# A change to a kernel

A Trainium2 kernel in Tile. Each change is traced through the code before it is run; then its result is given, and at the end why.

## The inputs

From the reference program:

~~~python
D_MODEL = 1024
BATCH = 1
SEQ = 1024
DEPTH = 2
GRID_W = 64
CTX_LEN = 256
MIX_WIDTH = D_MODEL
F_GROUPS = 4
F_CH = MIX_WIDTH // 2 // F_GROUPS
F_WIDTH = F_GROUPS * F_CH
H_DIFF = 4
DH = MIX_WIDTH // 2 // H_DIFF // 2
DV = 2 * DH
QK_WIDTH = H_DIFF * 2 * DH
ATT_WIDTH = H_DIFF * DV
F0 = 0
Q0 = F0 + F_WIDTH
K0 = Q0 + QK_WIDTH
V0 = K0 + QK_WIDTH
G0 = V0 + ATT_WIDTH
EVEN_IN = G0 + MIX_WIDTH
CONV_WIDTH = MIX_WIDTH
CONV_K = 3
ODD_IN = 4 * CONV_WIDTH
N_EVEN = (DEPTH + 1) // 2
N_ODD = DEPTH // 2
ROPE_BASE = 10000.0
Q_BLOCK = 128
EPS = 1e-6
ATTN_SCALE = DH ** -0.5
DEPTH_2 = 1
D_RG = D_MODEL
RG_BLOCK_W = 256
RG_BLOCKS = D_RG // RG_BLOCK_W
CONV_W = 4
RG_C = 8.0
HG_EXPAND = 128
HG_HEADS = D_MODEL // HG_EXPAND
HG_DK = HG_EXPAND
HG_DV = D_MODEL // HG_HEADS
HG_CHUNK = 32
F_MIN = 1e-30
D_FF = 4 * D_MODEL
NORM_EPS = 1e-6
SPLIT_SIZES = (D_RG, D_RG, HG_HEADS * HG_DK, HG_HEADS * HG_DK, HG_HEADS * HG_DV, HG_HEADS * HG_DV, D_MODEL, D_MODEL)
def setup_inputs(seed=0):
    out = dict(first_inputs(seed))
    for name, value in second_inputs(seed + 1).items():
        if name != "x":
            out[name + "_2"] = value
    return out
def setup_inputs(seed=0):
    import zlib
    import numpy as np
    out = dict(_drawn_inputs(seed))
    spreads = {}
    factors = {'even_q_norm': 8.0,
     'even_k_norm': 8.0,
     'even_lambda_q1': 8.0,
     'even_lambda_q2': 3.228,
     'even_subln': 6.681,
     'norm_mix_2': 7.257,
     'b_r_2': 45.131,
     'b_i_2': 35.306,
     'hg_norm_2': 24.88,
     'norm_mlp_2': 18.59,
     'norm_final_2': 7.419,
     'conv_b_2': 6.322}
    for name, (base, spread) in spreads.items():
        noise = np.random.default_rng([zlib.crc32(name.encode()), seed]).standard_normal(out[name].shape)
        drawn = base * np.exp(spread * noise) if base else spread * noise
        out[name] = __import__('jax').numpy.asarray(drawn.astype(out[name].dtype))
    for name, factor in factors.items():
        out[name] = (out[name] * factor).astype(out[name].dtype)
    return out
~~~

## The kernel

This version passes the check below. Parts that the changes do not touch are left out, as marked.

~~~python
import math
from contextlib import ExitStack
import numpy as np
import concourse.bass as bass
import concourse.tile as tile
from concourse import mybir
from concourse._compat import with_exitstack
F32 = mybir.dt.float32
F32R = mybir.dt.float32r
U32 = mybir.dt.uint32
AF = mybir.ActivationFunctionType
ALU = mybir.AluOpType
AX = mybir.AxisListType
PSUM = bass.MemoryType.PSUM
DRAM = bass.MemoryType.DRAM
P = 128
N = 1024
HN = 512
NCTX = 256
NK = N + NCTX
KT = 8
EPS = 1e-6
F_MIN = 1e-30
LAM_INIT = 0.8 - 0.6 * math.exp(0.0)
_COLS = {}
_ncol = 0
for _n, _w in (
    ("norm_g", 16), ("ada_b", 48), ("odd_conv_w", 24), ("norm_mix", 8), ("conv_w", 32),
    ("conv_b", 8), ("b_r", 8), ("b_i", 8), ("lam", 8), ("lb", 8), ("norm_mlp", 8),
    ("norm_final", 8), ("hg_norm", 1), ("subln", 1), ("q_norm", 1), ("k_norm", 1),
):
# ... lines 32 to 38 stand in the diff
    dbg = dbg or {}
    V, A, G, TE, SY = nc.vector, nc.scalar, nc.gpsimd, nc.tensor, nc.sync
    def dump(name, ap):
        if name in dbg:
            SY.dma_start(out=dbg[name], in_=ap)
    const = ctx.enter_context(tc.tile_pool(name="const", bufs=1))
    dr = ctx.enter_context(tc.tile_pool(name="dr", bufs=1, space=DRAM))
    cols = const.tile([P, NCOL], F32, name="cols")
    SY.dma_start(out=cols, in_=t["cols"])
    def col(name, i=0, n=1):
        o = _COLS[name][0]
        return cols[:, o + i : o + i + n]
    ident = const.tile([P, P], F32, name="ident")
    SY.dma_start(out=ident, in_=t["ident"])
    ones = const.tile([P, P], F32, name="ones")
    G.memset(ones, 1.0)
    bones = const.tile([P, P], F32, name="bones")
    G.memset(bones, 0.0)
    G.memset(bones[0:64, 0:64], 1.0)
    G.memset(bones[64:128, 64:128], 1.0)
    epsc = const.tile([P, 1], F32, name="epsc")
    G.memset(epsc, EPS)
    onec = const.tile([P, 1], F32, name="onec")
# ... lines 62 to 71 stand in the diff
    fo_d = dr.tile([4, P, N], F32, name="fo_d")
    y_d = dr.tile([7, P, N], F32, name="y_d")
# ... lines 74 to 86 stand in the diff
        for i, (ah, al, bh, bl) in enumerate(pairs):
            TE.matmul(ps, ah, bh, start=(first and i == 0), stop=False)
            TE.matmul(ps, ah, bl, start=False, stop=False)
            TE.matmul(ps, al, bh, start=False, stop=(last and i == n - 1))
    def wx(w, X, half, k):
        wh, wl = w
        xh, xl = X[half]
        return wh[:, k * P : (k + 1) * P], wl[:, k * P : (k + 1) * P], xh[:, k, :], xl[:, k, :]
    def gemm(psp, w, X, half, tag="g"):
        ps = psp.tile([P, HN], F32, tag=tag, name="ps_" + tag)
        mm3(ps, [wx(w, X, half, k) for k in range(KT)])
        return ps
    def newton_rstd(ss, n, wk, w=HN, bufs=2):
        r0 = wk.tile([P, w], F32, tag="nr%d" % w, bufs=bufs, name="nr_r")
        A.activation(r0, ss, AF.Abs_reciprocal_sqrt, bias=epsc, scale=1.0 / n)
        v = wk.tile([P, w], F32, tag="nr%d" % w, bufs=bufs, name="nr_v")
        V.tensor_scalar(out=v, in0=ss, scalar1=1.0 / n, scalar2=EPS, op0=ALU.mult, op1=ALU.add)
        r = wk.tile([P, w], F32, tag="rr%d" % w, bufs=2, name="nr_o")
        A.activation(r, r0, AF.Square)
        V.tensor_tensor(out=r, in0=r, in1=v, op=ALU.mult)
        V.scalar_tensor_tensor(out=r, in0=r, scalar=-3.0, in1=r0, op0=ALU.add, op1=ALU.mult)
        return r
# ... lines 109 to 120 stand in the diff
    class Stats:
        def __init__(self, wk):
            self.wk, self.n, self.sqs = wk, 0, []
            self.acc = wk.tile([P, HN], F32, tag="acc", name="acc", bufs=2)
        def add(self, x):
            self.n += 1
            if self.n == 1:
                A.activation(self.acc, x, AF.Square)
                return
            sq = self.wk.tile([P, HN], F32, tag="sq", name="sq", bufs=2)
            A.activation(sq, x, AF.Square)
            if self.n < KT:
                G.tensor_tensor(out=self.acc, in0=self.acc, in1=sq, op=ALU.add)
            else:
                self.last = sq
        def rstd(self, psp, tag="g"):
# ... lines 137 to 141 left out
    def residual_gemm(wsrc, X, xprev, gate, xnew, psp, wk, store, after):
        st = [Stats(wk) for _ in range(2)]
        for grp in GROUPS:
            ws = [load_w(wsrc[m]) for m in grp]
            for half in range(2):
                cs = slice(half * HN, (half + 1) * HN)
# ... lines 148 to 159 left out
                if grp[-1] == KT - 1:
                    with tc.high_priority(offset=120):
                        after(half, st[half])
    adac = const.tile([P, 48], F32, name="adac")
    adax = const.tile([P, 16], F32, name="adax")
    s0 = const.tile([P, 8], F32, name="s0")
    s0c = const.tile([P, 8], F32, name="s0c")
    s1 = const.tile([P, 8], F32, name="s1")
    s2 = const.tile([P, 8], F32, name="s2")
    s3 = const.tile([P, 8], F32, name="s3")
    s4 = const.tile([P, 8], F32, name="s4")
    for s_, nm in ((s2, "norm_mix"), (s3, "norm_mlp"), (s4, "norm_final")):
        V.tensor_scalar(out=s_, in0=col(nm, 0, 8), scalar1=-0.5, scalar2=None, op0=ALU.mult)
    lamneg = const.tile([P, 1], F32, name="lamneg")
    qs = const.tile([P, 8, 4, 2], F32, name="qs")
    def scale_cols(dst, sc, g):
        V.tensor_scalar(out=dst, in0=sc, scalar1=-0.5, scalar2=-0.5, op0=ALU.mult, op1=ALU.add)
        V.tensor_tensor(out=dst, in0=dst, in1=g, op=ALU.mult)
# ... lines 178 to 246 stand in the diff
            lj = wk.tile([P, 64], F32, tag="lj", name="lj", bufs=1)
            for j in range(2):
                V.scalar_tensor_tensor(out=lj, in0=lq[:, 2 * j, :], scalar=1.0, in1=lq[:, 2 * j + 1, :],
                                       op0=ALU.mult, op1=ALU.mult, accum_out=lsum[:, j : j + 1])
            lexp = wk.tile([P, 2], F32, tag="lexp", name="lexp", bufs=1)
            A.activation(lexp, lsum, AF.Exp)
            V.tensor_tensor(out=lamneg, in0=lexp[:, 1:2], in1=lexp[:, 0:1], op=ALU.subtract)
            V.tensor_scalar(out=lamneg, in0=lamneg, scalar1=-LAM_INIT, scalar2=None, op0=ALU.add)
        dump("hh0", h[0][0].bitcast(F32))
        hcp = sa.enter_context(tc.tile_pool(name="hcp", bufs=1))
        hch = hcp.tile([P, KT, NCTX], F32R, name="hch")
        hcl = hcp.tile([P, KT, NCTX], F32R, name="hcl")
        with ExitStack() as sc_:
            wk = sc_.enter_context(tc.tile_pool(name="wkc0", bufs=2))
            V.tensor_tensor(out=adax, in0=adax, in1=col("ada_b", 0, 16), op=ALU.add)
            scale_cols(s0c, adax[:, 8:16], col("norm_g", 0, 8))
            xc = wk.tile([P, KT, NCTX], F32, tag="xc", name="xc", bufs=1)
            SY.dma_start(out=xc, in_=t["ctxT"].rearrange("k p n -> p k n"))
            ps = psp.tile([P, HN], F32, tag="g6", name="ps_nc")
            for k in range(KT):
                sq = wk.tile([P, HN], F32, tag="sq", name="sqc", bufs=3)
                A.activation(sq[:, :NCTX], xc[:, k, :], AF.Square)
                TE.matmul(ps[:, :NCTX], ones, sq[:, :NCTX], start=(k == 0), stop=(k == KT - 1))
            r = newton_rstd(ps[:, :NCTX], float(N), wk, NCTX)
            for k in range(KT):
                norm_tile(xc[:, k, :], r, s0c[:, k : k + 1], adax[:, k : k + 1], hch[:, k, :], hcl[:, k, :], wk)
        with ExitStack() as skq:
            wk = skq.enter_context(tc.tile_pool(name="wkk", bufs=2))
            ropec = wk.tile([P, N], F32, tag="ropec", name="ropec", bufs=1)
            ropes = wk.tile([P, N], F32, tag="ropes", name="ropes", bufs=1)
            SY.dma_start(out=ropec, in_=t["ropec"])
            SY.dma_start(out=ropes, in_=t["ropes"])
            def t2(name, dt=F32):
                return wk.tile([P, HN], dt, tag="t2", name=name, bufs=10)
            def gps(i):
                return "g%d" % (i % 4 + 2)
            def rope(ps, g, cs, dst):
                kg = t2("kg")
# ... lines 285 to 293 stand in the diff
                for half in range(2):
                    cs = slice(half * HN, (half + 1) * HN)
                    ps = gemm(psp, w, h, half, tag=gps(2 * hd + half))
                    sq = t2("qsq")
                    A.activation(sq, ps, AF.Square)
                    for b in range(4):
                        TE.matmul(psq[:, half * 4 + b, hd, :], sq[:, b * P : (b + 1) * P], bones[:, 0:128:64], start=True, stop=True)
                    qq = t2("qq")
# ... lines 302 to 309 stand in the diff
            for hd in range(4):
                w = load_w(wsrc[8 + hd])
                for o, n, half in ((0, HN, 0), (HN, HN, 1), (N, NCTX, None)):
                    if half is None:
                        ps = psp.tile([P, HN], F32, tag=gps(ip), name="ps_kc")
                        mm3(ps[:, :n], [(w[0][:, k * P : (k + 1) * P], w[1][:, k * P : (k + 1) * P], hch[:, k, :], hcl[:, k, :]) for k in range(KT)])
                    else:
                        ps = gemm(psp, w, h, half, tag=gps(ip))
                    ip += 1
                    sq = t2("ksq")
                    A.activation(sq[:, :n], ps[:, :n], AF.Square)
                    pn = psp.tile([P, HN], F32, tag="g%d" % (ip % 2), name="ps_kn")
                    TE.matmul(pn[:, :n], bones, sq[:, :n], start=True, stop=True)
                    r = newton_rstd(pn[:, :n], 64.0, wk, n)
                    kk = t2("kk")
                    if half is None:
                        A.activation(kk[:, :n], ps[:, :n], AF.Copy, scale=col("k_norm"))
                    else:
                        rope(ps, col("k_norm"), slice(half * HN, (half + 1) * HN), kk)
# ... lines 329 to 336 stand in the diff
            dftl = wf.tile([P, 4, 2, 256], F32R, name="dftl", bufs=1)
            for i in range(4):
                ds_ = wf.tile([P, HN], F32, tag="ds", name="ds_", bufs=1)
                SY.dma_start(out=ds_, in_=t["dft"][i])
                split(ds_, dfth[:, i].rearrange("p a b -> p (a b)"), dftl[:, i].rearrange("p a b -> p (a b)"))
            dc = wf.tile([P, 256], F32, tag="dc", name="dc", bufs=1)
            SY.dma_start(out=dc, in_=t["dchan"])
            alt = wf.tile([P, HN], F32, tag="alt", name="alt", bufs=1)
            SY.dma_start(out=alt, in_=t["alt"].broadcast_to([P, HN]))
            for g in range(4):
                u = U[g]
                ue = wf.tile([P, HN + 1], F32, tag="ue", name="ue", bufs=1)
                uo = wf.tile([P, HN], F32, tag="uo", name="uo", bufs=1)
                V.tensor_tensor(out=ue[:, 1:HN], in0=u[:, 1:HN], in1=u[:, N - 1 : HN : -1], op=ALU.add)
                A.activation(ue[:, 0 : HN + 1 : HN], u[:, 0 : HN + 1 : HN], AF.Copy)
                V.tensor_tensor(out=uo[:, 1:HN], in0=u[:, 1:HN], in1=u[:, N - 1 : HN : -1], op=ALU.subtract)
# ... lines 353 to 360 left out
                jk = wf.tile([P, HN], F32, tag="pp", name="jk2", bufs=1)
# ... lines 362 to 375 left out
                fo = wf.tile([P, N], F32, tag="fo", name="fo", bufs=1)
# ... lines 377 to 394 left out
            for n2 in range(2):
                ws = [load_w(t["w_ev"][2 * n2 + i]) for i in range(2)]
                for tt in range(10):
                    ps = psp.tile([P, HN], F32, tag="g%d" % (tt % 6), name="ps_v")
                    prs = []
                    for k in range(KT):
                        if tt >= 8:
                            lh, ll = hch[:, k, (tt - 8) * P : (tt - 7) * P], hcl[:, k, (tt - 8) * P : (tt - 7) * P]
                        else:
                            hf, o = divmod(tt * P, HN)
                            lh, ll = h[hf][0][:, k, o : o + P], h[hf][1][:, k, o : o + P]
                        c0 = (k % 4) * 256
                        prs.append((lh, ll, ws[k // 4][0][:, c0 : c0 + 256], ws[k // 4][1][:, c0 : c0 + 256]))
                    mm3(ps[:, :256], prs)
                    vh = wf.tile([P, 256], F32R, tag="t1", name="vh", bufs=4)
                    vl = wf.tile([P, 256], F32R, tag="t1", name="vl", bufs=4)
# ... lines 411 to 542 stand in the diff
    ph = ctx.enter_context(ExitStack())
    wn = ph.enter_context(tc.tile_pool(name="wn", bufs=2))
    e2b = ph.enter_context(tc.tile_pool(name="e2b", bufs=2))
    def e2at(name, dt=F32):
        return e2a.tile([P, KT, HN], dt, tag="e", name=name)
    def e2bt(name, dt=F32):
        return e2b.tile([P, KT, HN], dt, tag="e", name=name)
    def hpair(alloc, name):
        return alloc(name + "h", F32R), alloc(name + "l", F32R)
    x1 = [e2at("x1_%d" % i) for i in range(2)]
    h1 = []
    def after(half, st):
        r = st.rstd(psp, "c")
        hp = hpair(e2bt if half == 0 else e1t, "h1_%d" % half)
        for k in range(KT):
            norm_tile(x1[half][:, k, :], r, s1[:, k : k + 1], adac[:, 24 + k : 25 + k], hp[0][:, k, :], hp[1][:, k, :], wn)
# ... lines 559 to 562 left out
    with ExitStack() as sd:
        wd = sd.enter_context(tc.tile_pool(name="wkd", bufs=1))
        for ct in range(KT):
            wb = [load_w(t["w_oi"][s * 8 + ct]) for s in (1, 2)]
# ... lines 567 to 575 left out
            wb = [load_w(t["w_oi"][s * 8 + ct]) for s in (3, 0)]
            for half in range(2):
                pg = gemm(psp, wb[0], h1, half)
                pb = gemm(psp, wb[1], h1, half)
                sg = wk.tile([P, HN], F32, tag="t2", name="sgo", bufs=4)
# ... lines 581 to 603 left out
    with ExitStack() as sr:
# ... lines 605 to 611 left out
        A.activation(la, la, AF.Exp, scale=-1.0)
        V.tensor_scalar(out=lw, in0=la, scalar1=2.0, scalar2=None, op0=ALU.add)
        V.reciprocal(out=lw, in_=lw)
        V.tensor_tensor(out=lw, in0=la, in1=lw, op=ALU.mult)
        V.tensor_tensor(out=lz, in0=lw, in1=lw, op=ALU.mult)
# ... lines 617 to 620 left out
        V.scalar_tensor_tensor(out=lp, in0=lp, scalar=2.0, in1=lw, op0=ALU.mult, op1=ALU.mult)
        V.tensor_scalar(out=sp, in0=col("lam", 0, 8), scalar1=-1.0, scalar2=0.0, op0=ALU.mult, op1=ALU.max)
        V.tensor_tensor(out=sp, in0=sp, in1=lp, op=ALU.add)
        V.tensor_scalar(out=sp, in0=sp, scalar1=4.0, scalar2=None, op0=ALU.mult)
        for b in range(4):
# ... lines 626 to 650 left out
            for j in range(2):
                ct = 2 * b + j
                gts = []
                for gi, nm in ((0, "b_r"), (1, "b_i")):
                    gt = wr.tile([P, N], F32, tag="gt", name="gt", bufs=4)
                    for half in range(2):
                        cs = slice(half * HN, (half + 1) * HN)
                        ps = psp.tile([P, HN], F32, tag="c", name="ps_gt")
                        prs = []
                        for k in range(2):
                            c0 = ((gi * 2 + j) * 2 + k) * P
# ... lines 662 to 680 left out
                for half in range(2):
                    cs = slice(half * HN, (half + 1) * HN)
# ... lines 683 to 691 left out
    wh_ = hp_.enter_context(tc.tile_pool(name="wkh", bufs=1))
# ... lines 693 to 696 left out
    V.tensor_tensor(out=sm1, in0=col("lb", 0, 8), in1=col("lb", 0, 8), op=ALU.subtract)
    A.activation(sm1, sm1, AF.Exp)
    V.reciprocal(out=oml, in_=sm1)
    V.tensor_tensor(out=sm1, in0=sm1, in1=oml, op=ALU.mult)
    V.tensor_tensor(out=lb, in0=sm1, in1=sm1, op=ALU.subtract)
    V.tensor_scalar(out=lb, in0=lb, scalar1=0.0, scalar2=1.0, op0=ALU.max, op1=ALU.min)
    V.tensor_scalar(out=oml, in0=lb, scalar1=-1.0, scalar2=1.0, op0=ALU.mult, op1=ALU.add)
    V.tensor_scalar(out=hgc, in0=col("hg_norm"), scalar1=-0.5, scalar2=None, op0=ALU.mult)
    msk = wh_.tile([P, 5, 256], F32, name="msk")
    SY.dma_start(out=msk, in_=t["masks"])
# ... lines 707 to 710 left out
    for hd in range(8):
# ... lines 712 to 715 left out
        for half in range(2):
            cs = slice(half * HN, (half + 1) * HN)
# ... lines 718 to 724 left out
        for half in range(2):
            cs = slice(half * HN, (half + 1) * HN)
            ps = gemm(psp, w, h2, half)
            A.activation(qq[:, cs], ps, AF.Silu)
        if hd % 2 == 0:
            ws = [load_w(t["w_hv"][hd + i]) for i in range(2)]
# ... lines 731 to 738 left out
        vh = vt[:, :, (hd % 2) * P : (hd % 2) * P + P]
# ... lines 740 to 742 left out
        fe, fo = fv[:, :, 0], fv[:, :, 1]
        rf = wh_.tile([P, HN], F32, tag="rf", name="rf", bufs=1)
        V.reciprocal(out=rf, in_=fo)
        V.tensor_tensor(out=qv[:, :, 1], in0=qv[:, :, 1], in1=fo, op=ALU.mult)
        V.tensor_tensor(out=kv[:, :, 1], in0=kv[:, :, 1], in1=rf, op=ALU.mult)
        def diag_scores():
            ps = psp.tile([P, HN], F32, tag="c", name="ps_lv")
            pv = ps[:, :256].rearrange("p (c u) -> p c u", c=8)
# ... lines 751 to 757 left out
        ps = diag_scores()
        V.tensor_tensor(out=p32, in0=ps, in1=msk[:, 0, :], op=ALU.mult)
        T = wh_.tile([P, HN], F32, tag="T", name="T2", bufs=2)
        G.tensor_tensor(out=T, in0=fe, in1=fo, op=ALU.mult)
        V.tensor_tensor(out=qv, in0=qv, in1=fe.unsqueeze(2).broadcast_to([P, HN, 2]), op=ALU.mult)
        V.tensor_tensor(out=kv, in0=kv, in1=fo.unsqueeze(2).broadcast_to([P, HN, 2]), op=ALU.mult)
        Pm = Pb[0]
        b = 2
        for lev in range(6):
# ... lines 767 to 769 left out
            elif b == 32:
                ps = psp.tile([P, HN], F32, tag="c", name="ps_32")
                pv = ps[:, :256].rearrange("p (c u) -> p c u", c=8)
                for c in range(8):
                    for g in (0, 2):
                        s_ = c * P + g * 32
# ... lines 776 to 782 left out
            else:
                ps = psp.tile([P, HN], F32, tag="c", name="ps_64")
                pv = ps.rearrange("p (c u) -> p c u", c=8)
# ... lines 786 to 789 left out
            nb = N // (2 * b)
# ... lines 791 to 800 left out
        for c0 in (0, 4):
            cn = min(4, 7 - c0)
            pt = psp.tile([P, 4, P], F32, tag="c", name="ps_ke")
# ... lines 804 to 807 left out
        for c0 in (0, 4):
# ... lines 809 to 821 left out
        for half in range(2):
            po = psp.tile([P, 4, P], F32, tag="c", name="ps_ho")
# ... lines 824 to 829 left out
            if "o2" in dbg:
                od = wk.tile([P, HN], F32, tag="t2", name="od", bufs=4)
                V.tensor_copy(od, pof)
                SY.dma_start(out=dbg["o2"][hd][:, half * HN : (half + 1) * HN], in_=od)
            sq = wh_.tile([P, HN], F32, tag="sq", name="hsq", bufs=2)
            A.activation(sq, pof, AF.Square)
            pn = psp.tile([P, HN], F32, tag="c", name="ps_hn")
# ... lines 837 to 850 left out
    wn = ctx.enter_context(tc.tile_pool(name="wn2", bufs=2))
# ... lines 852 to 854 left out
    for half in range(2):
# ... lines 856 to 868 left out
        st = [Stats(wn) for _ in range(2)]
# ... lines 870 to 927 left out
    ], axis=1)
# ... lines 929 to 946 left out
    half = 32
    freqs = (f(10000.0) ** (-np.arange(0, half, 2, dtype=f) / f(half))).astype(f)
    pr = np.repeat(np.arange(N // 64, dtype=f), 64)
    pc = np.tile(np.arange(64, dtype=f), N // 64)
    rc, rs = np.zeros((P, N), f), np.zeros((P, N), f)
# ... lines 952 to 955 left out
        rs[p] = np.sin(ang) * (-1.0 if d % 32 < 16 else 1.0)
# ... lines 957 to 963 left out
    sc = 1.0 / math.sqrt(N * P)
# ... lines 965 to 967 left out
    ms = [((si // 2 == ti // 2) & (si <= ti)).astype(f)]
# ... lines 969 to 989 left out
~~~

## The check

Each version is built for the chip and then run in the instruction-level simulator with its race detector on. The run must end, and the outputs must be finite and agree with the reference within bounds. A version can fail by a data race, a semaphore race, a deadlock, NaN or inf, wrong values, a read of memory that it has not written, or a refusal by the build. The simulator fills memory that was never written with NaN and refuses most reads of bytes that still belong to an earlier tile. Tile gives a tile its slot at its first write; tiles of one tag take their slots in the order in which the code first writes them, while other ready work may be reordered; a deadlock over slots is found when the kernel is built.

## Change 1, to the kernel above

~~~diff
--- before.py
+++ after.py
@@ -32,7 +32,7 @@
     _COLS[_n] = (_ncol, _w)
     _ncol += _w
 NCOL = _ncol
-AOFF = (450, 450, 300, 150)
+CFG = dict(manual=0, gfirst=2)
 @with_exitstack
 def hybrid_stack(ctx: ExitStack, tc: tile.TileContext, t, out, dbg=None):
     nc = tc.nc
@@ -62,10 +62,8 @@
     G.memset(onec, 1.0)
     x1_d = dr.tile([KT, P, N], F32, name="x1_d")
     x2_d = dr.tile([KT, P, N], F32, name="x2_d")
-    kh_d = dr.tile([4, P, NK], F32, name="kh_d")
-    kl_d = dr.tile([4, P, NK], F32, name="kl_d")
-    qh_d = dr.tile([4, P, N], F32, name="qh_d")
-    ql_d = dr.tile([4, P, N], F32, name="ql_d")
+    k_d = dr.tile([4, 2, P, NK], F32, name="k_d")
+    q_d = dr.tile([4, 2, 2, P, 2, HN], F32, name="q_d")
     vh_d = dr.tile([10, P, 512], F32, name="vh_d")
     vl_d = dr.tile([10, P, 512], F32, name="vl_d")
     sg_d = dr.tile([4, P, N], F32, name="sg_d")
@@ -74,13 +72,17 @@
     class W:
         pool = None
         nb = (2, 3, 3)
-    def load_w(ap, lo=None):
-        ws = W.pool.tile([P, 1024], F32, tag="ws", name="ws", bufs=W.nb[0])
-        SY.dma_start(out=ws, in_=ap)
-        wh = W.pool.tile([P, 1024], F32R, tag="wh", name="wh", bufs=W.nb[1])
-        A.activation(wh, ws, AF.Copy)
-        wl = W.pool.tile([P, 1024], F32R, tag="wl", name="wl", bufs=W.nb[2])
-        (lo or V).tensor_tensor(out=wl, in0=ws, in1=wh.bitcast(F32), op=ALU.subtract)
+    def load_w(ap, parts=1, pool=None, nb=None):
+        pool, nb = pool or W.pool, nb or W.nb
+        ws = pool.tile([P, 1024], F32, tag="ws", name="ws", bufs=nb[0])
+        wh = pool.tile([P, 1024], F32R, tag="wh", name="wh", bufs=nb[1])
+        wl = pool.tile([P, 1024], F32R, tag="wl", name="wl", bufs=nb[2])
+        n = 1024 // parts
+        for i in range(parts):
+            c_ = slice(i * n, (i + 1) * n)
+            SY.dma_start(out=ws[:, c_], in_=ap[:, c_])
+            A.activation(wh[:, c_], ws[:, c_], AF.Copy)
+            V.tensor_tensor(out=wl[:, c_], in0=ws[:, c_], in1=wh[:, c_].bitcast(F32), op=ALU.subtract)
         return wh, wl
     def mm3(ps, pairs, first=True, last=True):
         n = len(pairs)
@@ -109,12 +111,16 @@
     def split(src, hi, lo):
         A.activation(hi, src, AF.Copy)
         V.tensor_tensor(out=lo, in0=src, in1=hi.bitcast(F32), op=ALU.subtract)
-    def norm_tile(x, r, s, sh, hh, hl, wk):
-        tt = wk.tile([P, x.shape[1]], F32, tag="nt", name="nt", bufs=2)
+    def norm_tile(x, r, s, sh, hh, hl, wk, pool=False):
+        w_ = x.shape[1]
+        tt = wk.tile([P, w_], F32, tag="nt%d" % w_, name="nt", bufs=2)
         V.scalar_tensor_tensor(out=tt, in0=x, scalar=s, in1=r, op0=ALU.mult, op1=ALU.mult)
+        if pool and sh is not None:
+            A.activation(tt, tt, AF.Identity, bias=sh)
+            sh = None
         if sh is None:
             A.activation(hh, tt, AF.Copy)
-            V.tensor_tensor(out=hl, in0=tt, in1=hh.bitcast(F32), op=ALU.subtract)
+            (G if pool else V).tensor_tensor(out=hl, in0=tt, in1=hh.bitcast(F32), op=ALU.subtract)
         else:
             A.activation(hh, tt, AF.Identity, bias=sh)
             V.scalar_tensor_tensor(out=hl, in0=tt, scalar=sh, in1=hh.bitcast(F32), op0=ALU.add, op1=ALU.subtract)
@@ -178,69 +184,87 @@
     e1 = ctx.enter_context(tc.tile_pool(name="e1", bufs=4))
     def e1t(name, dt=F32):
         return e1.tile([P, KT, HN], dt, tag="e", name=name)
-    W.pool = ctx.enter_context(tc.tile_pool(name="wp", bufs=3))
+    def gate_out(psp, wk, ps, i, half, nb=3):
+        cs = slice(half * HN, (half + 1) * HN)
+        sg = wk.tile([P, HN], F32, tag="sg", name="sg", bufs=nb)
+        A.activation(sg, ps, AF.Silu)
+        if i >= 4:
+            SY.dma_start(out=sg_d[i - 4][:, cs], in_=sg)
+        else:
+            fo = wk.tile([P, HN], F32, tag="sg", name="fol", bufs=nb)
+            SY.dma_start(out=fo, in_=fo_d[i][:, cs])
+            V.tensor_tensor(out=sg, in0=sg, in1=fo, op=ALU.mult)
+            SY.dma_start(out=y_d[i][:, cs], in_=sg)
     wsrc = t["w_even"]
     swap16 = [(j + 16) % 32 for j in range(32)]
     with ExitStack() as sa:
         psp = sa.enter_context(tc.tile_pool(name="psa", bufs=1, space=PSUM))
+        W.pool = sa.enter_context(tc.tile_pool(name="wp", bufs=3))
+        W.nb = (2, 3, 3)
         up_ = sa.enter_context(tc.tile_pool(name="up_", bufs=4))
         cbp = sa.enter_context(tc.tile_pool(name="cbp", bufs=1))
         cb = cbp.tile([P, N], F32, name="cb")
         cx = cbp.tile([P, N], F32, name="cx")
-        def ada_tile(layer, j, both=False):
+        def aw_tile(layer, j):
             aw = cbp.tile([P, 1024], F32, tag="aw", name="aw", bufs=3)
             SY.dma_start(out=aw, in_=t["adaT"][layer, j])
+            return aw
+        def ada_v(layer, j):
             jk = cbp.tile([P, N], F32, tag="jk", name="jk", bufs=1)
-            V.scalar_tensor_tensor(out=jk, in0=aw, scalar=1.0, in1=cb, op0=ALU.mult, op1=ALU.mult,
+            V.scalar_tensor_tensor(out=jk, in0=aw_tile(layer, j), scalar=1.0, in1=cb, op0=ALU.mult, op1=ALU.mult,
                                    accum_out=adac[:, layer * 24 + j : layer * 24 + j + 1])
-            if both:
-                G.tensor_tensor(out=aw, in0=aw, in1=cx, op=ALU.mult)
-                A.activation(aw, aw, AF.Copy, accum_out=adax[:, j : j + 1])
+        def ada_g(layer, j, cvec, dst):
+            aw = aw_tile(layer, j)
+            G.tensor_tensor(out=aw, in0=aw, in1=cvec, op=ALU.mult)
+            A.activation(aw, aw, AF.Copy, accum_out=dst)
         h = [(e1t("hh%d" % i, F32R), e1t("hl%d" % i, F32R)) for i in range(2)]
         with ExitStack() as s1_:
             xe = s1_.enter_context(tc.tile_pool(name="xe", bufs=2))
             wk = s1_.enter_context(tc.tile_pool(name="wkn", bufs=2))
             x0 = [xe.tile([P, KT, HN], F32, tag="x0", name="x0_%d" % i) for i in range(2)]
             SY.dma_start(out=cb, in_=t["c"].broadcast_to([P, N]))
-            for half in range(2):
+            def load_x(half):
                 for q in range(4):
                     SY.dma_start(out=x0[half][:, 2 * q : 2 * q + 2, :],
                                  in_=t["xT"][2 * q : 2 * q + 2, :, half * HN : (half + 1) * HN].rearrange("k p n -> p k n"))
-            SY.dma_start(out=cx, in_=t["c_ctx"].broadcast_to([P, N]))
+            load_x(0)
+            load_x(1)
             A.activation(cb, cb, AF.Silu)
-            F_W = []
             rs = []
             for half in range(2):
+                acc = wk.tile([P, HN], F32, tag="acc", name="acc0")
+                for k in range(KT):
+                    sq = wk.tile([P, HN], F32, tag="sq", name="sq0", bufs=2)
+                    A.activation(acc if k == 0 else sq, x0[half][:, k, :], AF.Square)
+                    if k > 0:
+                        V.tensor_tensor(out=acc, in0=acc, in1=sq, op=ALU.add)
                 ps = psp.tile([P, HN], F32, tag="g%d" % half, name="ps_n0")
-                for k in range(KT):
-                    sq = wk.tile([P, HN], F32, tag="sq", name="sq0", bufs=3)
-                    A.activation(sq, x0[half][:, k, :], AF.Square)
-                    TE.matmul(ps, ones, sq, start=(k == 0), stop=(k == KT - 1))
+                TE.matmul(ps, ones, acc, start=True, stop=True)
                 rs.append(newton_rstd(ps, float(N), wk))
-            A.activation(cx, cx, AF.Silu)
-            fps = {}
+            F_W, fps = [], {}
             for k in range(KT):
-                ada_tile(0, k, True)
-                ada_tile(0, 8 + k, True)
+                ada_v(0, k)
+                ada_v(0, 8 + k)
+                if k == 0:
+                    F_W = [load_w(wsrc[g], 4, *((xe, (1, 1, 1)) if g == 3 else ())) for g in range(4)]
+                    fps = {(g, half): psp.tile([P, HN], F32, tag="g%d" % (2 * g + half), name="ps_f") for g in range(4) for half in range(2)}
                 V.tensor_tensor(out=adac[:, k : k + 9 : 8], in0=adac[:, k : k + 9 : 8], in1=col("ada_b", 0, 16)[:, k : k + 9 : 8], op=ALU.add)
                 scale_cols(s0[:, k : k + 1], adac[:, 8 + k : 9 + k], col("norm_g", k))
+                norm_tile(x0[0][:, k, :], rs[0], s0[:, k : k + 1], adac[:, k : k + 1], h[0][0][:, k, :], h[0][1][:, k, :], wk)
+                norm_tile(x0[1][:, k, :], rs[1], s0[:, k : k + 1], adac[:, k : k + 1], h[1][0][:, k, :], h[1][1][:, k, :], wk, True)
                 for half in range(2):
-                    norm_tile(x0[half][:, k, :], rs[half], s0[:, k : k + 1], adac[:, k : k + 1], h[half][0][:, k, :], h[half][1][:, k, :], wk)
-                if k == 0:
-                    F_W = [load_w(wsrc[g]) for g in range(3)]
-                    fps = {(g, half): psp.tile([P, HN], F32, tag="g%d" % (2 * g + half), name="ps_f") for g in range(3) for half in range(2)}
-                for g in range(3):
-                    for half in range(2):
+                    for g in range(4):
                         mm3(fps[g, half], [wx(F_W[g], h, half, k)], first=(k == 0), last=(k == KT - 1))
             U = []
             for g in range(4):
                 u = up_.tile([P, N], F32, tag="U", name="U", bufs=4)
-                if g == 3:
-                    F_W.append(load_w(wsrc[3]))
                 for half in range(2):
-                    ps = fps[g, half] if g < 3 else gemm(psp, F_W[3], h, half, tag="g%d" % (6 + half))
-                    A.activation(u[:, half * HN : (half + 1) * HN], ps, AF.Copy)
+                    A.activation(u[:, half * HN : (half + 1) * HN], fps[g, half], AF.Copy)
                 U.append(u)
+            SY.dma_start(out=cx, in_=t["c_ctx"].broadcast_to([P, N]))
+            A.activation(cx, cx, AF.Silu)
+            for j in range(16):
+                ada_g(0, j, cx, adax[:, j : j + 1])
             lq = wk.tile([P, 4, 64], F32, tag="lq", name="lq", bufs=1)
             SY.dma_start(out=lq.rearrange("p a b -> p (a b)"), in_=t["lamv"].broadcast_to([P, 256]))
             lsum = wk.tile([P, 2], F32, tag="lsum", name="lsum", bufs=1)
@@ -285,9 +309,16 @@
                 A.activation(kg, ps, AF.Copy, scale=g)
                 sh = t2("ksh")
                 V.stream_shuffle(out=sh, in_=kg, mask=swap16)
-                V.tensor_tensor(out=sh, in0=sh, in1=ropes[:, cs], op=ALU.mult)
+                G.tensor_tensor(out=sh, in0=sh, in1=ropes[:, cs], op=ALU.mult)
                 G.tensor_tensor(out=kg, in0=kg, in1=ropec[:, cs], op=ALU.mult)
                 V.tensor_tensor(out=dst, in0=kg, in1=sh, op=ALU.add)
+            for j in range(16, 24):
+                ada_g(0, j, cb, adac[:, j : j + 1])
+            V.tensor_tensor(out=adac[:, 16:24], in0=adac[:, 16:24], in1=col("ada_b", 16, 8), op=ALU.add)
+            for j in range(24):
+                ada_g(1, j, cb, adac[:, 24 + j : 25 + j])
+            V.tensor_tensor(out=adac[:, 24:48], in0=adac[:, 24:48], in1=col("ada_b", 24, 24), op=ALU.add)
+            scale_cols(s1, adac[:, 32:40], col("norm_g", 8, 8))
             psq = psp.tile([P, 8, 4, 2], F32, tag="g0", name="psq")
             for hd in range(4):
                 w = load_w(wsrc[4 + hd])
@@ -302,8 +333,9 @@
                     rope(ps, col("q_norm"), cs, qq)
                     qh, ql = t2("qh", F32R), t2("ql", F32R)
                     split(qq, qh, ql)
-                    SY.dma_start(out=qh_d[hd][:, cs], in_=qh.bitcast(F32))
-                    SY.dma_start(out=ql_d[hd][:, cs], in_=ql.bitcast(F32))
+                    for od in range(2):
+                        SY.dma_start(out=q_d[hd, half, :, od * 64 : od * 64 + 64, od], in_=qh.bitcast(F32))
+                        SY.dma_start(out=q_d[hd, half, :, 64 - od * 64 : 128 - od * 64, od], in_=ql.bitcast(F32))
             r = newton_rstd(psq.rearrange("p a b c -> p (a b c)"), 64.0, wk, 64)
             V.tensor_scalar(out=qs.rearrange("p a b c -> p (a b c)"), in0=r, scalar1=-0.5 * 0.125, scalar2=None, op0=ALU.mult)
             ip = 0
@@ -329,8 +361,8 @@
                     V.scalar_tensor_tensor(out=kk[:, :n], in0=kk[:, :n], scalar=-0.5, in1=r, op0=ALU.mult, op1=ALU.mult)
                     kh, kl = t2("kh", F32R), t2("kl", F32R)
                     split(kk[:, :n], kh[:, :n], kl[:, :n])
-                    SY.dma_start(out=kh_d[hd][:, o : o + n], in_=kh[:, :n].bitcast(F32))
-                    SY.dma_start(out=kl_d[hd][:, o : o + n], in_=kl[:, :n].bitcast(F32))
+                    SY.dma_start(out=k_d[hd, :, 0:64, o : o + n], in_=kh[:, :n].bitcast(F32))
+                    SY.dma_start(out=k_d[hd, :, 64:128, o : o + n], in_=kl[:, :n].bitcast(F32))
         with ExitStack() as sf:
             wf = sf.enter_context(tc.tile_pool(name="wkf", bufs=2))
             dfth = wf.tile([P, 4, 2, 256], F32R, name="dfth", bufs=1)
@@ -411,132 +443,204 @@
                     split(ps[:, :256], vh, vl)
                     SY.dma_start(out=vh_d[tt][:, n2 * 256 : n2 * 256 + 256], in_=vh.bitcast(F32))
                     SY.dma_start(out=vl_d[tt][:, n2 * 256 : n2 * 256 + 256], in_=vl.bitcast(F32))
-        for j in range(16, 24):
-            ada_tile(0, j)
-        V.tensor_tensor(out=adac[:, 16:24], in0=adac[:, 16:24], in1=col("ada_b", 16, 8), op=ALU.add)
-        for j in range(24):
-            ada_tile(1, j)
-        V.tensor_tensor(out=adac[:, 24:48], in0=adac[:, 24:48], in1=col("ada_b", 24, 24), op=ALU.add)
-        scale_cols(s1, adac[:, 32:40], col("norm_g", 8, 8))
-    NQ = 2
+            for i in (4, 5, 6, 7, 0, 1, 2, 3)[: CFG["gfirst"]]:
+                w = load_w(wsrc[16 + i])
+                for half in range(2):
+                    gate_out(psp, wf, gemm(psp, w, h, half, tag="g%d" % half), i, half, 2)
     with ExitStack() as sb:
         st = sb.enter_context(tc.tile_pool(name="stk", bufs=2))
         ab = sb.enter_context(tc.tile_pool(name="ab", bufs=2))
         wk = sb.enter_context(tc.tile_pool(name="wkb", bufs=2))
         psp = sb.enter_context(tc.tile_pool(name="psb", bufs=1, space=PSUM))
+        W.pool = sb.enter_context(tc.tile_pool(name="wb", bufs=2))
+        W.nb = (1, 2, 2)
         subc = wk.tile([P, 1], F32, tag="subc", name="subc", bufs=1)
         V.tensor_scalar(out=subc, in0=col("subln"), scalar1=-0.5 * (1.0 - LAM_INIT), scalar2=None, op0=ALU.mult)
-        def gate_tile(i):
-            w = load_w(wsrc[16 + i])
+        NU = 32
+        kt_, qt_, vt_ = {}, {}, {}
+        def load_k(hd, m):
+            k_ = st.tile([P, NK], F32R, tag="k", name="kst", bufs=3)
+            G.dma_start(out=k_, in_=k_d[hd, m])
+            kt_[hd, m] = k_
+        def load_q(hd, half):
+            for m in range(2):
+                q_ = st.tile([P, 2, HN], F32R, tag="q", name="qst", bufs=4)
+                G.dma_start(out=q_, in_=q_d[hd, half, m])
+                qt_[hd, half, m] = q_
+        def load_v(hd):
+            vh = st.tile([P, 10, P], F32R, tag="vh", name="vh", bufs=1)
+            vl = st.tile([P, 10, P], F32R, tag="vl", name="vl", bufs=1)
+            G.dma_start(out=vh, in_=vh_d[:, :, hd * P : (hd + 1) * P].rearrange("k p n -> p k n"))
+            G.dma_start(out=vl, in_=vl_d[:, :, hd * P : (hd + 1) * P].rearrange("k p n -> p k n"))
+            vt_[hd] = (vh, vl)
+        GATES = [4, 5, 6, 7, 0, 1, 2, 3][CFG["gfirst"] :]
+        gw = {}
+        def gate_w(i):
+            gw[i] = load_w(wsrc[16 + i])
+        def gate_mm(ps, i, half, k0, k1):
+            mm3(ps, [wx(gw[i], h, half, k) for k in range(k0, k1)], first=(k0 == 0), last=(k1 == KT))
+        s_, e_, z_, mx_, at_, o_ = {}, {}, {}, {}, {}, {}
+        def scores(u, m):
+            hd, qb = divmod(u, 8)
+            half, b = divmod(qb, 4)
+            k_, q_ = kt_[hd, m], qt_[hd, half, m]
+            ps = psp.tile([P, 3 * HN], F32, tag="s", name="ps_s", bufs=2)
+            for c0, n in ((0, HN), (HN, HN), (N, NCTX)):
+                for od in range(2):
+                    TE.matmul(ps[:, c0 : c0 + n], q_[:, od, b * P : (b + 1) * P], k_[:, c0 : c0 + n], start=(od == 0), stop=(od == 1))
+            s_[u, m] = ps[:, 0:NK]
+        def maxes(u, m):
+            hd, qb = divmod(u, 8)
+            mx = wk.tile([P, 2], F32, tag="mx", name="mx", bufs=4)
+            V.tensor_reduce(out=mx[:, 0:1], in_=s_[u, m], axis=AX.X, op=ALU.max)
+            V.scalar_tensor_tensor(out=mx[:, 1:2], in0=mx[:, 0:1], scalar=-1.0, in1=qs[:, qb, hd, m : m + 1], op0=ALU.mult, op1=ALU.mult)
+            mx_[u, m] = mx
+        def expo(u, m):
+            hd, qb = divmod(u, 8)
+            e = ab.tile([P, NK], F32, tag="e%d" % m, name="e%d" % m, bufs=1 + m)
+            z = wk.tile([P, 2], F32, tag="z", name="z", bufs=6)
+            A.activation(e, s_.pop((u, m)), AF.Exp, bias=mx_.pop((u, m))[:, 1:2], scale=qs[:, qb, hd, m : m + 1], accum_out=z[:, 0:1])
+            e_[u, m], z_[u, m] = e, z
+        def weigh0(u):
+            V.reciprocal(out=z_[u, 0][:, 1:2], in_=z_[u, 0][:, 0:1])
+            G.tensor_scalar(out=e_[u, 0], in0=e_[u, 0], scalar1=z_[u, 0][:, 1:2], scalar2=1.0, op0=ALU.mult, op1=ALU.mult)
+        def weigh1(u):
+            z = z_[u, 1]
+            V.reciprocal(out=z[:, 1:2], in_=z[:, 0:1])
+            V.tensor_tensor(out=z[:, 1:2], in0=z[:, 1:2], in1=lamneg, op=ALU.mult)
+        def combine(u):
+            V.scalar_tensor_tensor(out=e_[u, 1], in0=e_[u, 1], scalar=z_[u, 1][:, 1:2], in1=e_[u, 0], op0=ALU.mult, op1=ALU.add)
+        tp_ = {}
+        def trans(u, i):
+            if i == 0 and u % 2 == 0:
+                at_[u // 2] = (ab.tile([P, 10, 2 * P], F32R, tag="ath", name="ath", bufs=2), ab.tile([P, 10, 2 * P], F32R, tag="atl", name="atl", bufs=2))
+            k0 = 4 * i
+            kn = min(4, 10 - k0)
+            pt = psp.tile([P, 4, P], F32, tag="t", name="ps_t")
+            for k in range(kn):
+                TE.transpose(pt[:, k, :], e_[u, 1][:, (k0 + k) * P : (k0 + k + 1) * P], ident)
+            tp_[u, i] = (pt, k0, kn)
+        def tcopy(u, i):
+            pt, k0, kn = tp_[u, i]
+            A.activation(at_[u // 2][0][:, k0 : k0 + kn, (u % 2) * P : (u % 2 + 1) * P], pt[:, 0:kn, :], AF.Copy)
+        def tlow(u, i):
+            pt, k0, kn = tp_.pop((u, i))
+            sl = (slice(None), slice(k0, k0 + kn), slice((u % 2) * P, (u % 2 + 1) * P))
+            V.tensor_tensor(out=at_[u // 2][1][sl], in0=pt[:, 0:kn, :], in1=at_[u // 2][0][sl].bitcast(F32), op=ALU.subtract)
+        def pv(j, po, k0, k1):
+            vh, vl = vt_[j // 4]
+            ath, atl = at_[j]
+            mm3(po, [(vh[:, k, :], vl[:, k, :], ath[:, k, :], atl[:, k, :]) for k in range(k0, k1)], first=(k0 == 0), last=(k1 == 10))
+        y0 = []
+        def half_end(hd, half):
+            cs = slice(half * HN, (half + 1) * HN)
+            o = o_.pop((hd, half))
+            if "o" in dbg:
+                SY.dma_start(out=dbg["o"][hd][:, cs], in_=o)
+            sg = wk.tile([P, HN], F32, tag="sgl", name="sgl", bufs=1)
+            SY.dma_start(out=sg, in_=sg_d[hd][:, cs])
+            sq = wk.tile([P, HN], F32, tag="rr512", name="osq", bufs=2)
+            A.activation(sq, o, AF.Square)
+            pn = psp.tile([P, HN], F32, tag="g", name="ps_on")
+            TE.matmul(pn, ones, sq, start=True, stop=True)
+            r = newton_rstd(pn, float(P), wk)
+            V.scalar_tensor_tensor(out=o, in0=o, scalar=subc, in1=r, op0=ALU.mult, op1=ALU.mult)
+            V.tensor_tensor(out=o, in0=o, in1=sg, op=ALU.mult)
+            if hd < 3:
+                SY.dma_start(out=y_d[4 + hd][:, cs], in_=o)
+            else:
+                split(o, y0[half][0][:, 7, :], y0[half][1][:, 7, :])
+        def load_y0():
+            for i in range(2):
+                y0.append((e1t("y0h%d" % i, F32R), e1t("y0l%d" % i, F32R)))
             for half in range(2):
-                cs = slice(half * HN, (half + 1) * HN)
-                ps = gemm(psp, w, h, half)
-                sg = wk.tile([P, HN], F32, tag="sg", name="sg")
-                A.activation(sg, ps, AF.Silu)
-                if i >= 4:
-                    SY.dma_start(out=sg_d[i - 4][:, cs], in_=sg)
-                else:
-                    fo = wk.tile([P, HN], F32, tag="fo", name="fol", bufs=1)
-                    SY.dma_start(out=fo, in_=fo_d[i][:, cs])
-                    V.tensor_tensor(out=sg, in0=sg, in1=fo, op=ALU.mult)
-                    SY.dma_start(out=y_d[i][:, cs], in_=sg)
-        y0 = None
-        for hd in range(4):
-            if hd == 0:
-                gate_tile(4)
-                gate_tile(5)
-                gate_tile(6)
-            elif hd == 1:
-                gate_tile(7)
-                gate_tile(0)
-                gate_tile(1)
-            elif hd == 2:
-                gate_tile(2)
-                gate_tile(3)
-            if hd == 3:
-                y0 = [(e1t("y0h%d" % i, F32R), e1t("y0l%d" % i, F32R)) for i in range(2)]
-                for half in range(2):
-                    for k in range(7):
-                        yt = wk.tile([P, HN], F32, tag="sg", name="yt")
-                        SY.dma_start(out=yt, in_=y_d[k][:, half * HN : (half + 1) * HN])
-                        split(yt, y0[half][0][:, k, :], y0[half][1][:, k, :])
-            with tc.high_priority(offset=AOFF[hd]):
-                kq = []
-                for m in range(2):
-                    ka = st.tile([P, NK], F32R, tag="ka", name="ka")
-                    kb = st.tile([P, NK], F32R, tag="kb", name="kb")
-                    qt = st.tile([P, N], F32R, tag="qt", name="qt")
-                    ms = slice(m * 64, m * 64 + 64)
-                    for r2 in range(2):
-                        G.dma_start(out=ka[r2 * 64 : r2 * 64 + 64], in_=kh_d[hd][ms])
-                        G.dma_start(out=kb[r2 * 64 : r2 * 64 + 64], in_=kl_d[hd][ms])
-                    G.dma_start(out=qt[0:64], in_=qh_d[hd][ms])
-                    G.dma_start(out=qt[64:128], in_=ql_d[hd][ms])
-                    kq.append((ka, kb, qt))
-                vh = st.tile([P, 10, P], F32R, tag="vh", name="vh", bufs=1)
-                vl = st.tile([P, 10, P], F32R, tag="vl", name="vl", bufs=1)
-                G.dma_start(out=vh, in_=vh_d[:, :, hd * P : (hd + 1) * P].rearrange("k p n -> p k n"))
-                G.dma_start(out=vl, in_=vl_d[:, :, hd * P : (hd + 1) * P].rearrange("k p n -> p k n"))
-                for half in range(2):
-                    o = wk.tile([P, HN], F32, tag="o", name="o")
-                    for qg in range(4 // NQ):
-                        ath = ab.tile([P, 10, NQ * P], F32R, tag="ath", name="ath", bufs=2)
-                        atl = ab.tile([P, 10, NQ * P], F32R, tag="atl", name="atl", bufs=1)
-                        for q in range(NQ):
-                            qb = half * 4 + qg * NQ + q
-                            qsl = slice(qb * P, (qb + 1) * P)
-                            es, zs = [], []
-                            pc = psp.tile([P, 2, 256], F32, tag="sc", name="ps_sc")
-                            for m in range(2):
-                                ka, kb, qt = kq[m]
-                                ps = psp.tile([P, N], F32, tag="s", name="ps_s", bufs=2)
-                                for dst, c0, n in ((pc[:, m, :], N, 256), (ps[:, 0:HN], 0, HN), (ps[:, HN:N], HN, HN)):
-                                    TE.matmul(dst, qt[:, qsl], ka[:, c0 : c0 + n], start=True, stop=False)
-                                    TE.matmul(dst, qt[:, qsl], kb[:, c0 : c0 + n], start=False, stop=True)
-                                mx = wk.tile([P, 4], F32, tag="mx", name="mx", bufs=4)
-                                V.tensor_reduce(out=mx[:, 0:1], in_=pc[:, m, :], axis=AX.X, op=ALU.max)
-                                V.tensor_reduce(out=mx[:, 1:2], in_=ps, axis=AX.X, op=ALU.max)
-                                V.tensor_tensor(out=mx[:, 2:3], in0=mx[:, 0:1], in1=mx[:, 1:2], op=ALU.max)
-                                sc = qs[:, qb, hd, m : m + 1]
-                                V.scalar_tensor_tensor(out=mx[:, 3:4], in0=mx[:, 2:3], scalar=-1.0, in1=sc, op0=ALU.mult, op1=ALU.mult)
-                                e = ab.tile([P, NK], F32, tag="e%d" % m, name="e%d" % m, bufs=2)
-                                z = wk.tile([P, 3], F32, tag="z", name="z", bufs=4)
-                                A.activation(e[:, N:NK], pc[:, m, :], AF.Exp, bias=mx[:, 3:4], scale=sc, accum_out=z[:, 0:1])
-                                A.activation(e[:, 0:N], ps, AF.Exp, bias=mx[:, 3:4], scale=sc, accum_out=z[:, 1:2])
-                                V.tensor_tensor(out=z[:, 2:3], in0=z[:, 0:1], in1=z[:, 1:2], op=ALU.add)
-                                V.reciprocal(out=z[:, 2:3], in_=z[:, 2:3])
-                                es.append(e)
-                                zs.append(z[:, 2:3])
-                            c1 = wk.tile([P, 1], F32, tag="c1", name="c1", bufs=4)
-                            V.tensor_tensor(out=c1, in0=zs[1], in1=lamneg, op=ALU.mult)
-                            G.tensor_scalar(out=es[0], in0=es[0], scalar1=zs[0], scalar2=1.0, op0=ALU.mult, op1=ALU.mult)
-                            V.scalar_tensor_tensor(out=es[1], in0=es[1], scalar=c1, in1=es[0], op0=ALU.mult, op1=ALU.add)
-                            for k0 in range(0, 10, 4):
-                                kn = min(4, 10 - k0)
-                                pt = psp.tile([P, 4, P], F32, tag="t", name="ps_t")
-                                for k in range(kn):
-                                    TE.transpose(pt[:, k, :], es[1][:, (k0 + k) * P : (k0 + k + 1) * P], ident)
-                                hi = ath[:, k0 : k0 + kn, q * P : (q + 1) * P]
-                                A.activation(hi, pt[:, 0:kn, :], AF.Copy)
-                                V.tensor_tensor(out=atl[:, k0 : k0 + kn, q * P : (q + 1) * P], in0=pt[:, 0:kn, :], in1=hi.bitcast(F32), op=ALU.subtract)
-                        po = psp.tile([P, NQ * P], F32, tag="o", name="ps_o")
-                        mm3(po, [(vh[:, k, :], vl[:, k, :], ath[:, k, :], atl[:, k, :]) for k in range(10)])
-                        A.activation(o[:, qg * NQ * P : (qg + 1) * NQ * P], po, AF.Copy)
-                    if "o" in dbg:
-                        SY.dma_start(out=dbg["o"][hd][:, half * HN : (half + 1) * HN], in_=o)
-                    sq = wk.tile([P, HN], F32, tag="rr512", name="osq", bufs=2)
-                    A.activation(sq, o, AF.Square)
-                    pn = psp.tile([P, HN], F32, tag="o", name="ps_on")
-                    TE.matmul(pn, ones, sq, start=True, stop=True)
-                    r = newton_rstd(pn, float(P), wk)
-                    sg = wk.tile([P, HN], F32, tag="sgl", name="sgl", bufs=1)
-                    SY.dma_start(out=sg, in_=sg_d[hd][:, half * HN : (half + 1) * HN])
-                    V.scalar_tensor_tensor(out=o, in0=o, scalar=subc, in1=r, op0=ALU.mult, op1=ALU.mult)
-                    V.tensor_tensor(out=o, in0=o, in1=sg, op=ALU.mult)
-                    if hd < 3:
-                        SY.dma_start(out=y_d[4 + hd][:, half * HN : (half + 1) * HN], in_=o)
-                    else:
-                        split(o, y0[half][0][:, 7, :], y0[half][1][:, 7, :])
+                for k in range(7):
+                    yt = wk.tile([P, HN], F32, tag="sg", name="yt", bufs=3)
+                    SY.dma_start(out=yt, in_=y_d[k][:, half * HN : (half + 1) * HN])
+                    split(yt, y0[half][0][:, k, :], y0[half][1][:, k, :])
+        for m in range(2):
+            load_k(0, m)
+        load_q(0, 0)
+        load_v(0)
+        load_q(0, 1)
+        units = [(i, half) for i in GATES for half in range(2)]
+        if units:
+            gate_w(units[0][0])
+        gcur, gnext, gps, glate = None, 0, None, None
+        for i in range(NU + 4):
+            u, p = i, i - 1
+            if u < NU:
+                hd, qb = divmod(u, 8)
+                if hd < 3:
+                    if qb == 1:
+                        load_k(hd + 1, 0)
+                    if qb == 4:
+                        load_q(hd + 1, 0)
+                    if qb == 7:
+                        load_k(hd + 1, 1)
+                if hd > 0 and qb == 1:
+                    load_q(hd, 1)
+                if hd > 0 and qb == 3:
+                    load_v(hd)
+            if p >= 0 and p < NU:
+                combine(p)
+            if u < NU:
+                scores(u, 0)
+                maxes(u, 0)
+                scores(u, 1)
+            if 0 <= p < NU:
+                trans(p, 0)
+                tcopy(p, 0)
+            if u < NU:
+                expo(u, 0)
+                maxes(u, 1)
+                expo(u, 1)
+            if 0 <= p < NU:
+                tlow(p, 0)
+            if u < NU:
+                weigh0(u)
+            j = (i - 3) // 2
+            po = None
+            if i >= 3 and i % 2 == 1 and j < NU // 2:
+                po = psp.tile([P, 2 * P], F32, tag="g", name="ps_o")
+                pv(j, po, 0, 6)
+            elif gnext < len(units):
+                gi, ghalf = units[gnext]
+                gps = psp.tile([P, HN], F32, tag="g", name="ps_g")
+                gate_mm(gps, gi, ghalf, 0, 4)
+            if 0 <= p < NU:
+                trans(p, 1)
+                tcopy(p, 1)
+                tlow(p, 1)
+            if u < NU:
+                weigh1(u)
+            if po is not None:
+                pv(j, po, 6, 10)
+                hd_, pr = divmod(j, 4)
+                if pr % 2 == 0:
+                    o_[hd_, pr // 2] = wk.tile([P, HN], F32, tag="o", name="o", bufs=2)
+                A.activation(o_[hd_, pr // 2][:, (pr % 2) * 256 : (pr % 2 + 1) * 256], po, AF.Copy)
+                at_.pop(j)
+            elif gps is not None:
+                gate_mm(gps, gi, ghalf, 4, 8)
+            if 0 <= p < NU:
+                trans(p, 2)
+                tcopy(p, 2)
+                tlow(p, 2)
+            if gps is not None:
+                gate_out(psp, wk, gps, gi, ghalf)
+                gps = None
+                gnext += 1
+                if gnext < len(units) and units[gnext][1] == 0:
+                    gate_w(units[gnext][0])
+                if gnext == len(units):
+                    load_y0()
+            if po is not None and (j % 4) % 2 == 1:
+                half_end(hd_, pr // 2)
+    if "STOPA" in dbg:
+        return
+    W.pool = ctx.enter_context(tc.tile_pool(name="wc", bufs=3))
+    W.nb = (2, 3, 3)
     wk = ctx.enter_context(tc.tile_pool(name="wkc", bufs=4))
     psp = ctx.enter_context(tc.tile_pool(name="psc", bufs=4, space=PSUM))
     e2a = ctx.enter_context(tc.tile_pool(name="e2a", bufs=2))
~~~

### Trace

1. The hunks in order.
   - `AOFF` gives way to `CFG = dict(manual=0, gfirst=2)`.
   - DRAM scratch `kh_d/kl_d/qh_d/ql_d` becomes `k_d` [4,2,P,NK] and `q_d` [4,2,2,P,2,HN].
   - `load_w` gains parts, a pool and buffer counts.
   - `norm_tile` gains a Pool path and width-named tags.
   - Phase A: `gate_out` is added, `wp` moves inside `sa`, the four F groups use PSUM tags g0..g7, the fourth weight sits in `xe`, and `ada_v`/`ada_g` are split.
   - `rope` moves one multiply to GpSimd, and the ada work moves into the key/query phase.
   - q and k are stored stacked. Two gates run at the end of phase A.
   - Phase B becomes a software pipeline over 32 units with PSUM tags s, t, g, SBUF tags k, q, vh, vl, e0, e1, ath, atl, and a `load_y0`.
   - A new pool `wc` follows.

2. Stacked operands. For `od=0`, `q_d[hd, half, :, 0:64, 0]` takes qh and rows 64:128 take ql. For `od=1`, qh goes to 64:128 and ql to 0:64. `k_d` holds kh in rows 0:64 and kl in 64:128. The two matmuls give qh·kh + ql·kl and ql·kh + qh·kl, the full product. Source row m*64+d matches destination (m, d). The destination view is [2,64,512] against a [128,512] source: equal counts in equal order. Whether the builder accepts the differing ranks is not shown.

3. Does phase A still fit? Bytes per partition:
   - const: 768 (cols) + 1536 + 64 + 192 + 64 + 192 + 32 + 256 = 3104.
   - e1 65536, wp 8×4096 = 32768, up_ 16384, cbp 24576.
   - xe 32768 + 12288 = 45056.
   - wkn: acc, sq, nr512, rr512, nt512 at 4096 each = 20480, plus about 1344.
   - Sum 209248. The Trainium skill's SBUF page gives about 208 KiB usable, 212992. It fits there by about 3,600, and the larger later stage with `hcp` and `wkf`, 211136, by about 1,700.

4. Phase B space: 3104 + 65536 + st (15360 + 16384 + 10240 = 41984) + ab (5120 + 10240 + 20480 + 20480 = 56320) + wkb (sg 6144, o 4096, sgl 2048, rr512 4096, nr512 4096, smalls 352 = 20832) + wb 20480 = 208256. It also fits.

5. PSUM in phase B. "s" is [P, 1536] fp32 = 3 banks, two buffers = 6; "t" one, "g" one: 8 banks. Each matmul slice (0..511, 512..1023, 1024..1279) stays in one bank with its own start. In phase A `"g%d" % (2 * g + half)` reaches 0..7, and `ps_n0` in g0/g1 is read by `newton_rstd` before `fps` first writes there. This closes.

6. Operand legality of the moved work. `G.tensor_tensor(out=sh, in0=sh, in1=ropes[:, cs], ...)`, `(G if pool else V).tensor_tensor(out=hl, in0=tt, ...)` and `weigh0` all name SBUF tiles; no Pool operand is in PSUM. In the Pool path `sh` is added into `tt` once, then set to None, so the low part is tt − hh with the bias already in. Correct.

7. Slot order in phase B.
   - e0 (1 buffer): `combine(p)` stands before `expo(u, 0)`, so the old reader comes first.
   - e1 (2 buffers): unit u is last read in iteration u+1, and slot reuse comes at u+2.
   - at (2): pair 0 is read by `pv` at i=3, pair 2 first written at i=5.
   - k (3): `load_k(1,1)` at i=7 waits for `scores(7,0)`, traced just after. Those scores need k(0,0), q and a freed "s" tile, all fed by work already issued; nothing on them waits for that load.
   - v (1): `load_v(hd)` at i=8hd+3; the last `pv` of the previous head is j=4hd−1 at i=8hd+1.
   - q (4): (1,0) loads at i=4, after `scores(3)`.
   No cycle appears.

8. The "g" tag. At odd i from 3 to 33 it carries `po` and then, for odd j, `pn`; in the other trips, while units remain, `gps`. `gps` is read by the Silu of `gate_out` before the next trip. Closed.

9. Who writes sg_d before `half_end`? Gates 4 and 5 run in phase A, giving sg_d[0] and sg_d[1]. `GATES` = [6,7,0,1,2,3], 12 units. Gate 6 runs at i=0,1 and gate 7 at i=2,4. The first read of sg_d[2] comes at head 2, i=21. Closed.

10. When does `load_y0` run, and are all seven y_d rows written then? Units are consumed at i=0,1,2 (three), then i=4,6,8,10,12,14,16,18,20 (nine). So `gnext == len(units)` holds at i=20, and there `load_y0()` is traced. It reads `y_d[k]` for k in 0..6, both halves.
   - Rows 0..3 come from gates 0..3, the last at i=20, just before the call.
   - Rows 4..6 come from `SY.dma_start(out=y_d[4 + hd][:, cs], in_=o)` in `half_end`, which runs at i=2j+3 for odd j. Head 0: j=1,3, i=5,9. Head 1: j=5,7, i=13,17. Head 2: j=9,11, i=21,25.
   So `y_d[6]` is read at i=20, while its halves are written at i=21 and i=25.

11. Can reordering rescue it? Dependencies follow the traced order, so the read at i=20 against the write at i=21 is a write-after-read edge: the later write waits for the read. No other line shown writes `y_d[6]`, since `gate_out` writes `y_d[i]` only for i<4, and `dr` has one buffer per tile. The read returns never-written DRAM on every schedule. In the removed code the same load stood at `hd == 3`, after head 2 had finished.

12. Where the bytes go: `split(yt, y0[half][0][:, 6, :], ...)` puts NaN in hi and lo of channel tile 6. `half_end(3, ...)` writes only tile 7, so nothing overwrites tile 6. y0 holds the mixer output that the following residual product contracts over; its call is left out. NaN there spreads to every output column. The accesses are ordered, so no race is reported.

13. Remaining check: y0 takes the four e1 slots of `h`. The last use of `h` is the gate matmul at i=20, before `load_y0`, so no deadlock.

14. Weighing. Space and PSUM totals close, though SBUF margins are narrow. The rank mismatch in step 2 is only possible. The premature read of `y_d[6]` is certain. It is a read of never-written scratch, but the simulator fills such memory with NaN rather than refusing it, so the expected symptom is NaN met on the way to the output; a direct report of an unwritten read is the second candidate.

Verdict before the run: it produces NaN or inf (chance of passing: 4 in 100).

### Result

The version produced NaN or inf.

~~~text
NonfiniteError: y_d_82 has 65536 nan elements, 100%
~~~

## Trying a fix

Step 10 found it: `load_y0` at i=20 precedes head 2's `half_end` stores to `y_d[6]` at i=21 and 25. The 65536 elements are 128 × 512, one half row, fully unwritten. The load must follow the second store and precede `half_end(3, 0)` at i=29.

~~~diff
--- before.py
+++ after.py
@@ -634,8 +634,8 @@
                 if gnext < len(units) and units[gnext][1] == 0:
                     gate_w(units[gnext][0])
-                if gnext == len(units):
-                    load_y0()
             if po is not None and (j % 4) % 2 == 1:
                 half_end(hd_, pr // 2)
+                if hd_ == 2 and pr == 3:
+                    load_y0()
     if "STOPA" in dbg:
         return
~~~

At j=11, i=25, every row 0 to 6 has been stored, so the load takes read-after-write edges. The gates finish at i=20, freeing the four `e1` slots of `h`, and `y0` exists before `half_end(3, 0)` at i=29. No tile or buffer is added, so space totals stand. What remains is a second fault in head 3 or later that the stopped run hid; the traced slot orders make that unlikely. Chance of passing: 88 in 100.

The patched version passed the check.

The run confirms that moving the call to i=25 clears the NaN and that head 3's later work hid no second fault; the patched version was not run on a chip. It cures the fault, giving up the earlier load of rows 0 to 5, stored by i=17 or i=20. The new trigger no longer tests `gnext`: with `gfirst=0` the last of sixteen units would come at i=28, after the load; with the printed 2 it comes at i=20.

## Why change 1 failed

A read gets what was written before it in traced order, and by the check's statement unwritten memory is NaN; no schedule can place a later write first. Before the change the load stood under `if hd == 3:`, after head 2 had ended, so every row was stored. A chip would be harmed: the code orders the read before the write, so tile 6 would hold stale bytes. Not run.

The trace in hindsight. Step 10 decided it, and step 11 closed off rescue by reordering; both hold. The doubt in step 2 about the differing ranks is settled: the patched version keeps those transfers and passed. Step 14's choice between NaN and a reported unwritten read is settled as NaN, met already at the load of `y_d`. Step 12's spread to the output rested on a left-out call and was not needed. Step 13's freed slots still serve, since the patched load comes later still.

To carry over. When a load is moved earlier in a software-pipelined loop, compute the trip of every write to each row it loads, including rows written by another stage, and check that each is traced before the load, in an earlier trip or earlier in the same trip, as the store of the second half of row 6 is in the patch.
